# A change to a kernel

A Trainium2 kernel in raw Bass. Each change is traced through the code before it is run; then its result is given, and at the end why.

## The inputs

From the reference program:

~~~python
D_MODEL = 1024
BATCH = 1
SEQ = 512
DEPTH = 1
CHUNK = 64
N_PREV_CHUNKS = 8
BAND_CHUNKS = N_PREV_CHUNKS + 1
N_HEADS = 16
HEAD_DIM = 64
D_ATTN = N_HEADS * HEAD_DIM
D_CONV = D_MODEL
CONV_WIDTH = 3
MAX_REL = 256
D_FF = 4 * D_MODEL
N_BRANCHES = 2
EPS = 1e-6
NEG_INF = -1e30
DEPTH_2 = 2
F32 = jnp.float32
N_MIXERS = 4
GRID_W = 64
MEM_LEN = 256
NORM_EPS = 1e-6
ATT_HEADS = 16
ATT_KV_HEADS = 4
ATT_HEAD_DIM = D_MODEL // ATT_HEADS
ATT_Q_W = ATT_HEADS * ATT_HEAD_DIM
ATT_KV_W = ATT_KV_HEADS * ATT_HEAD_DIM
ROPE_THETA = 10000.0
WINDOW = 128
ATT_BLOCK = 128
NA_ROWS_MAX = 8
NA_COLS = 16
NA_QCOLS = 16
NA_KCOLS = NA_QCOLS + NA_COLS
X_HEADS = 4
X_HEAD_DIM = 128
X_W = X_HEADS * X_HEAD_DIM
HG_KEY_DIM = 128
HG_HEADS = D_MODEL // HG_KEY_DIM
HG_VAL_DIM = D_MODEL // HG_HEADS
HG_W = HG_HEADS * HG_KEY_DIM
HG_CHUNK = 16
SSM_INNER = 2 * D_MODEL
SSM_HEAD_DIM = 64
SSM_HEADS = SSM_INNER // SSM_HEAD_DIM
SSM_GROUPS = 8
SSM_HEADS_PER_GROUP = SSM_HEADS // SSM_GROUPS
def setup_inputs(seed=0):
    out = dict(first_inputs(seed))
    for name, value in second_inputs(seed + 1).items():
        if name != "x":
            out[name + "_2"] = value
    return out
def setup_inputs(seed=0):
    import zlib
    import numpy as np
    out = dict(_drawn_inputs(seed))
    spreads = {}
    factors = {'q_norm_g': 8.0,
     'k_norm_g': 8.0,
     'conv_b': 4.901,
     'b_gate': 8.0,
     'mem_norm_g_2': 4.602,
     'a_sink_2': 8.0,
     'b_lb_logits_2': 60.632,
     'ffn_conv_b_2': 4.283,
     'b_norm_g_2': 8.0}
    for name, (base, spread) in spreads.items():
        noise = np.random.default_rng([zlib.crc32(name.encode()), seed]).standard_normal(out[name].shape)
        drawn = base * np.exp(spread * noise) if base else spread * noise
        out[name] = jnp.asarray(drawn.astype(out[name].dtype))
    for name, factor in factors.items():
        out[name] = (out[name] * factor).astype(out[name].dtype)
    return out
~~~

## The kernel

This version passes the check below. Parts that the changes do not touch are left out, as marked.

~~~python
import itertools
from contextlib import ExitStack
import numpy as np
import concourse.bass as bass
from concourse import mybir
F32 = mybir.dt.float32
F32R = mybir.dt.float32r
ALU = mybir.AluOpType
ACT = mybir.ActivationFunctionType
P = 128
T = 512
D = 1024
DT = D // P
# ... lines 14 to 17 left out
RING = 6
SLOT_TILES = 8
# ... lines 20 to 70 left out
class Stage:
    def __init__(self, name, cbs, kt, first_slot, first_cb, prev):
        self.name, self.cbs, self.kt = name, cbs, kt
        self.first_slot, self.first_cb, self.prev = first_slot, first_cb, prev
        self.slots = cbs * kt // SLOT_TILES
        self.lead = name in LEAD
        self.free = None
    def made(self, c):
        if self.lead and c < BANKS:
            return self.first_slot + BANKS * self.kt // SLOT_TILES
        if self.kt % SLOT_TILES == 0:
            return c * (self.kt // SLOT_TILES) + self.first_slot + self.kt // SLOT_TILES
        return self.first_slot + ((c + 1) * self.kt - 1) // SLOT_TILES + 1
def place_accumulators(stages, names):
    last, turn = {}, 0
    for name in names:
        st = stages[name]
        st.banks, st.before = [], []
        for c in range(MEM // P if name.startswith("memv") else st.cbs):
# ... lines 90 to 96 left out
            st.banks.append(bank)
# ... lines 98 to 104 left out
    def wait(self):
        if self.last is not None:
            self.eng.wait_ge(*self.last)
    def __call__(self, ins, sem=None):
        sem = self.own if sem is None else sem
# ... lines 110 to 115 left out
class Joined:
    def __init__(self, first, tiles, second):
        self.first, self.tiles, self.second = first, tiles, second
    def __getitem__(self, index):
        _, k, cols = index
        return self.first[:, k, cols] if k < self.tiles else self.second[:, k - self.tiles, cols]
class Unit:
    def __init__(self, q, k, width, bias, scale, sink, v, out_part, out_cols, last, dst, bank, blocks, at=0, heads_bias=None):
# ... lines 124 to 126 left out
        self.heads_bias, self.bank, self.at, self.blocks = heads_bias, bank, at, blocks
def build(nc, stream, x_in, mem_in, consts_in, rope_in, params_in, masks_in, ext_in, out):
    stages = {}
# ... lines 130 to 138 left out
    with ExitStack() as ctx:
        def sem(name):
            return ctx.enter_context(nc.semaphore(name))
        KB = 1024
# ... lines 143 to 145 left out
        w_raw = sb("w_raw", [RING, D], 0)
# ... lines 147 to 157 left out
        small = {}
# ... lines 159 to 165 left out
        for i, name in enumerate(["zero", "k_g8", "eps_d", "eps_q", "eps_v", "root_warm"]):
# ... lines 167 to 219 left out
        y_all = sb("y_all", [DT, T], 64 * KB)
# ... lines 221 to 244 left out
        acc = [ctx.enter_context(nc.psum_tensor(f"acc{i}", [P, T], F32)) for i in range(BANKS)]
        ps_s = [ctx.enter_context(nc.psum_tensor(f"ps_s{i}", [P, T], F32)) for i in range(2)]
        ps_t = ctx.enter_context(nc.psum_tensor("ps_t", [P, T], F32))
        ps_o = ctx.enter_context(nc.psum_tensor("ps_o", [P, T], F32))
# ... lines 249 to 254 left out
        loaded = [sem(f"loaded{i}") for i in range(RING)]
        bias_in = [sem(f"bias_in{i}") for i in range(2)]
        zero_made = sem("zero_made")
# ... lines 258 to 263 left out
        for s in stages.values():
            s.free = sem(f"free_{s.name}")
        place_accumulators(stages, [name for name, _, _ in STAGES if name not in TOKENS])
        banks = [*acc, *ps_s, ps_o, ps_t]
        SCORE_BANKS = [4, 5, 2, 3]
        dve_own = sem("dve_own")
# ... lines 270 to 272 left out
        h_ready = sem("h_ready")
# ... lines 274 to 293 left out
        u_squared = sem("u_squared")
        u_hi_made = sem("u_hi_made")
        hid_made = sem("hid_made")
        hid_hi_made = sem("hid_hi_made")
        y_sq = sem("y_sq")
        y_sq_used = sem("y_sq_used")
        y_sum = sem("y_sum")
        y6_made = sem("y6_made")
        ya_made = sem("ya_made")
        ya_sq = sem("ya_sq")
        ya_sum = sem("ya_sum")
# ... lines 305 to 310 stand in the diff
        y_rstd = sem("y_rstd")
        rms_ready = sem("rms_ready")
        rms_used = sem("rms_used")
        vt_done = sem("vt_done")
        v_ready = sem("v_ready")
        rope_half = sem("rope_half")
        s_ready = sem("s_ready")
        s_used = sem("s_used")
        p_ready = sem("p_ready")
        pn_ready = sem("pn_ready")
        pt_made = sem("pt_made")
# ... lines 322 to 363 left out
        for pair in range(HEADS // 2):
            for t, parity in itertools.product(range(BLOCKS), range(2)):
                h, off = 2 * pair + parity, HEAD_DIM * parity
                cols, last = slice(t * P, (t + 1) * P), parity == 1 and t == BLOCKS - 1
# ... lines 368 to 382 left out
        for layer in range(2):
            for h in range(X_HEADS):
                for t in range(BLOCKS):
                    units_x[layer].append(Unit(
                        q=xq[:, h, t * P:(t + 1) * P], k=mem_k[layer][:, h, :], width=MEM, bias=small["zero"][:].to_broadcast([P, MEM]),
# ... lines 388 to 397 left out
        for name, i, turn_, counts in SIDE:
            for count in counts:
                for _ in range(count):
# ... lines 401 to 404 left out
        after = lambda turn_: turn_ + (turn_ % TURN != TURN - 1)
# ... lines 406 to 409 left out
        HEAD_TILES = [0, 8, 18, 26, 36, 40]
        b_in_turn = lambda j: next(i for i, end in enumerate(B_IN_CUT) if end >= (j + 1) * DT)
        TOKEN_BANKS = [0, 1, 2, 3, 4, 5, 6, 0, 1, 2, 3, 4, 5, 6, 0, 1, 2, 3, 4, 5, 7, 6, 0, 1]
        token_bank = [banks[i] for i in TOKEN_BANKS]
        def token_free(i):
            before = [j for j in range(i) if TOKEN_BANKS[j] == TOKEN_BANKS[i]]
            return (stages[TOKENS[before[-1] // BLOCKS]].free, before[-1] % BLOCKS + 1) if before else None
        def token_made(i):
            g, b = divmod(i, BLOCKS)
            st = stages[TOKENS[g]]
            return (tok_made, (BLOCKS - 1) * g + b + 1) if b < BLOCKS - 1 else (slot_done, st.first_slot + st.slots)
# ... lines 421 to 426 stand in the diff
        ACT_SLOTS = range(stages["b_in"].first_slot + 11, stages["b_out"].first_slot + 7)
        block = ctx.enter_context(nc.Block())
        @block.sync
# ... lines 430 to 437 stand in the diff
            sp.dma_start(masks_f32[:], masks_in).then_inc(masks_loaded, 16)
            with sp.Fori(1, n_slots // RING, 1) as it:
                for s in range(RING):
                    sp.wait_ge(slot_done, it * RING + (s + 1 - RING))
                    sp.dma_start(w_raw[:, s, :], stream[bass.ds(it * RING + s, 1)].rearrange("a p n -> p (a n)"))\
                        .then_inc(loaded[s], 16)
            for b in range(BLOCKS):
                for first in (0, DT // 2):
                    cols, tiles = slice(b * P, (b + 1) * P), slice(first, first + DT // 2)
                    sp.wait_ge(last_x, DT * b + first + DT // 2)
                    sp.dma_start(out[:, tiles, cols], x_res[:, tiles, cols]).then_inc(stored, 16)
            sp.wait_ge(stored, 16 * 2 * BLOCKS)
        @block.gpsimd
        def _(pool):
            def split(slot):
                s = slot % RING
                pool.wait_ge(loaded[s], 16 * (slot // RING + 1))
                raw = w_raw[:, s, :]
# ... lines 456 to 459 left out
                else:
                    hi_done, first = hi_made, 2 * (slot - len(ACT_SLOTS) * (slot > ACT_SLOTS[0]))
                    for half in (slice(0, D // 2), slice(D // 2, D)):
                        nc.gpsimd.tensor_copy(hi[:, half], raw[:, half]).then_inc(hi_made, 1)
                parts = 2 if slot < 2 else 4
                for i in range(parts):
                    part = slice(i * D // parts, (i + 1) * D // parts)
                    end = i + 1 == parts or 2 * (i + 1) == parts
                    pool.wait_ge(hi_done, first + 1 + 2 * i // parts)
                    nc.gpsimd.tensor_tensor(lo[:, part], raw[:, part], f32(hi[:, part]), ALU.subtract).then_inc(
                        low_quarter if not end else split_made if i + 1 == parts else low_half, 1)
            nc.gpsimd.memset(small["zero"][:], 0.0).then_inc(zero_made, 1)
# ... lines 472 to 478 stand in the diff
                split(slot)
        @block.tensor
        def _(pe):
            n = {"sq": 0, "y": 0, "rms": 0, "v": 0, "unit": 0, "o": 0, "copied": 0, "h": 0, "x": 0}
            t_free = []
            def out_free():
                if n["copied"]:
                    pe.wait_ge(o_copied, n["copied"])
                if n["o"]:
                    pe.wait_ge(o_taken, n["o"])
            def take_t(sem_, value):
# ... lines 490 to 500 left out
            def bank_free(st, c):
                if st.before[c] is not None:
                    before, i = st.before[c]
                    pe.wait_ge(before.free, i + 1)
                elif st.name == "conv":
                    pe.wait_ge(stages["v1"].free, c + 3)
# ... lines 507 to 511 left out
            def products(st, c, x_hi, x_lo, ready=None):
                bank_free(st, c)
                for k in range(st.kt):
                    tile = c * st.kt + k
                    if tile % SLOT_TILES == 0:
                        pe.wait_ge(split_made, st.first_slot + tile // SLOT_TILES + 1)
                    if ready is not None:
                        ready(k)
                    three_passes(st, banks[st.banks[c]][:], (st.first_slot + tile // SLOT_TILES) % RING,
                                 tile % SLOT_TILES, x_hi, x_lo, k, T)
            def lead_step(st, k, x_hi, x_lo, cols=T, done=1):
                for c in range(BANKS):
# ... lines 524 to 526 left out
                    if tile % SLOT_TILES == 0:
                        pe.wait_ge(split_made, st.first_slot + tile // SLOT_TILES + 1)
                    three_passes(st, banks[st.banks[c]][:, 0:cols], (st.first_slot + tile // SLOT_TILES) % RING,
                                 tile % SLOT_TILES, x_hi, x_lo, k, cols, done)
            def half_lead(st, k, half, border, first):
                cols = HALVES[half]
                made, ready, at = (x_hi_made, h_ready, first) if half else (xa_made, ha_ready, SPLIT * border)
                if k % 2 == 0:
                    pe.wait_ge(split_made, st.first_slot + k // 2 + 1)
                pe.wait_ge(made, at + k + 1)
                s, t = (st.first_slot + k // 2) % RING, BANKS * (k % 2)
                for c in range(BANKS):
                    if k == 0 and half == 0:
                        bank_free(st, c)
                    ps = banks[st.banks[c]][:, cols]
# ... lines 542 to 544 left out
                for c in range(BANKS):
                    mm = nc.tensor.matmul(banks[st.banks[c]][:, cols], w_hi[:, s, t + c, :], h_lo[:, k, cols], start=False, stop=False)
                if half and k % 2:
                    mm.then_inc(slot_done, 1)
            def border_lead(st, border):
                first = n["h"]
                half_lead(st, 0, 0, border, first)
                border_sums()
                half_lead(st, 1, 0, border, first)
                border_rstd()
                half_lead(st, 2, 0, border, first)
                for k in range(SPLIT):
                    half_lead(st, k, 1, border, first)
                for k in range(SPLIT, st.kt):
                    pe.wait_ge(h_ready, first + k + 1)
# ... lines 560 to 566 left out
            def block_tiles(st, first, end, x_hi, x_lo, cols=T, done=1):
                for tile in range(first, end):
# ... lines 569 to 571 left out
                    if tile % SLOT_TILES == 0:
                        pe.wait_ge(split_made, st.first_slot + tile // SLOT_TILES + 1)
                    mm = three_passes(st, banks[st.banks[c]][:, 0:cols], (st.first_slot + tile // SLOT_TILES) % RING,
# ... lines 575 to 588 left out
            def sum_square(i, tiles, ones, cols=T, sq=square):
# ... lines 590 to 593 left out
                nc.tensor.matmul(ps_t[:, 0:cols], ones, sq[:, n["sq"] % sq.shape[1], 0:cols],
                                 start=(i == 0), stop=(i == tiles - 1)).then_inc(sq_used, 1)
# ... lines 596 to 608 left out
            def transpose_v(st, c, src, blocks=BLOCKS):
                n["v"] += 1
                take_t(v_ready, n["v"])
                pe.wait_ge(st.free, c + 1)
# ... lines 613 to 615 left out
            def scores(units, j):
# ... lines 617 to 622 left out
                for u in pair:
                    nc.tensor.matmul(banks[u.bank][:, u.at:u.at + u.width], u.q, u.k, start=True, stop=True).then_inc(s_ready, 1)
            def attention(units, p, p_t, also, begun=False):
                u0 = n["unit"]
                def turn_both(j):
                    take_t(pt_ready, u0 + 2 * j + 2)
                    pe.wait_ge(pn_ready, u0 + 2 * j + 2)
                    for i in range(2):
                        src = p[:, (u0 + 2 * j + i) % P_BUFS, units[2 * j].first:]
                        for b in range(2):
                            cols = slice((2 * i + b) * P, (2 * i + b + 1) * P)
# ... lines 634 to 643 left out
                def weigh(turn_):
# ... lines 645 to 647 left out
                    if units is units1 and turn_ == 0:
                        pe.wait_ge(stages["v1"].free, BLOCKS)
# ... lines 650 to 654 left out
                    for at, (lane, b, i) in enumerate(order):
                        g = groups[lane]
                        first, end = (0, len(g)) if i is None else (i, i + 1)
                        cols = slice((b - g[0].blocks[0]) * P, (b - g[0].blocks[0] + 1) * P)
                        mm = nc.tensor.matmul(
                            ps_o[g[0].out_part:g[0].out_part + rows, g[first].out_cols[0]:g[end - 1].out_cols[1]].rearrange("p (u n) -> p u n", n=P),
# ... lines 661 to 687 left out
            def tokens(g, x_hi, x_lo, ready, then):
                st = stages[TOKENS[g]]
                for s in range(st.slots):
                    slot = st.first_slot + s
                    pe.wait_ge(split_made, slot + 1)
                    for b in range(BLOCKS):
                        i, cols = g * BLOCKS + b, slice(b * P, (b + 1) * P)
                        if s == 0 and token_free(i) is not None:
                            pe.wait_ge(*token_free(i))
                        if s == 0 and token_bank[i] is ps_t:
                            take_t(st.free, b + 1)
# ... lines 699 to 723 left out
            def turn_tokens(g, at):
                if at in (2, 4, 6, 8):
                    b = at // 2 - 1
                    i = g * BLOCKS + b
                    take_t(qk_ready, i + 1)
                    pe.wait_ge(stages[TOKENS[g]].free, b + 1)
                    for c in range(BANKS):
                        cols = slice(c * P, (c + 1) * P)
                        mm = nc.tensor.transpose(ps_t[:, cols], qk_tok[:, i % 2, cols], const("ident"))
                    mm.then_inc(qk_turned, 1)
            def first_scores(at):
                if at in (3, 7):
# ... lines 736 to 741 stand in the diff
                tokens(g, h_hi, h_lo, None, lambda at, g=g: turn_tokens(g - 1, at))
            tokens(5, h_hi, h_lo, None, first_scores)
            conv_st = stages["conv"]
            attention(units1, probs, probs_t, {
                i: [lambda i=i: block_tiles(conv_st, CONV_TILES * i, CONV_TILES * (i + 1), h_hi, h_lo)] for i in range(len(units1))}, True)
            looped(stages["gate"], 4, h_hi, h_lo)
            st = stages["proj"]
            for c in range(st.cbs):
                if c % 2 == 0:
                    products(st, c, o_hi1, o_lo1, ready=waits_for(o_ready, 0) if c == 0 else None)
# ... lines 752 to 754 left out
            for half in range(2):
                looped(stages[f"up{half}"], 4, up_hi, up_lo, ready=waits_for(h_ready, n["h"]), then=early_norm)
# ... lines 757 to 763 left out
            def half_zero(half):
                nc.tensor.matmul(ps_t[:, 2 * half:2 * half + 2], const("ones"), small["zero"][:].to_broadcast([P, 2]), start=True, stop=False)
            def half_rstd(half, bank):
                for b in (2 * half, 2 * half + 1):
                    mm = nc.tensor.matmul(bank[:, b * P:(b + 1) * P], rstd[:, b:b + 1].to_broadcast([P, P]), const("ident"), start=True, stop=True)
                return mm
            def half_tiles(st, first, end, half, x_hi, x_lo):
                cols = HALVES[half]
                bank = ps_s[1] if half else banks[st.banks[DT - 1]]
                for k in range(first, end):
# ... lines 774 to 776 left out
                    if k == 0 or tile % SLOT_TILES == 0:
                        pe.wait_ge(split_made, st.first_slot + tile // SLOT_TILES + 1)
                    at, t = (st.first_slot + tile // SLOT_TILES) % RING, tile % SLOT_TILES
# ... lines 780 to 785 left out
            def last_block(st, x_hi, x_lo, sq):
                tiles = st.kt
                half_tiles(st, 0, tiles - 3, 0, x_hi, x_lo)
                n["rms"] += 1
                n["y"] += 1
                border.update(st=st, sq=sq[:, (DT - 1) % 2, :])
# ... lines 792 to 795 left out
                half_tiles(st, tiles - 3, tiles, 0, x_hi, x_lo).then_inc(ya_made, 1)
                pe.wait_ge(s_used, n["unit"])
                out_free()
                half_tiles(st, 0, 3, 1, x_hi, x_lo)
                pe.wait_ge(ya_sq, n["y"])
                half_sums(border["sq"], 0, True).then_inc(ya_sum, 1)
                half_tiles(st, 3, 6, 1, x_hi, x_lo)
                pe.wait_ge(ra_used, n["y"])
                half_rstd(0, ps_o).then_inc(ya_rstd, 1)
                half_tiles(st, 6, tiles, 1, x_hi, x_lo)
            def border_sums():
                half_zero(1)
                half_sums(rstd_in, 1, False)
# ... lines 809 to 815 stand in the diff
            border = {}
            def last_slot(st, s, blocks):
                slot = st.first_slot + s
                pe.wait_ge(split_made, slot + 1)
                for b in blocks:
                    cols = slice(b * P, (b + 1) * P)
                    if s == 0 and st.name == "last0":
                        bank_free(st, b)
                    for half in range(2):
                        k = 2 * s + half
                        if b == 0 and st.name == "last0":
                            pe.wait_ge(hid_ready, FF2 + k + 1)
                        hi, lo = (w[:, slot % RING, BANKS * half:BANKS * (half + 1), :].rearrange("p t n -> p (t n)") for w in (w_hi, w_lo))
                        out_ = banks[st.banks[b]][:]
# ... lines 830 to 836 left out
            def last_turn(b):
                for half in range(2):
                    bank = banks[stages["last0"].banks[2 * (b % 2) + half]]
# ... lines 840 to 896 left out
            lead(st, h_hi, h_lo, waits_for(h_ready, n["h"]), both_norms)
# ... lines 898 to 903 left out
            pe.wait_ge(st.free, XQ_FIRST - 1)
            def mem_values(st, first, end):
                for i in range(first, end):
                    k, b = divmod(i, MEM // P)
                    slot = st.first_slot + k // 2
# ... lines 909 to 913 left out
                    out_, cols = banks[st.banks[b]][:], slice(b * P, (b + 1) * P)
# ... lines 915 to 920 left out
            def side_step(name, i):
# ... lines 922 to 925 left out
                else:
                    if name == "memk0" and i < DT:
                        pe.wait_ge(h_ready, 3 * DT + i + 1)
# ... lines 929 to 932 left out
            def mem_ready():
                pe.wait_ge(stages["a_in"].free, stages["a_in"].cbs)
                for name in ("memk0", "memv0"):
                    pe.wait_ge(stages[name].free, len(stages[name].banks))
# ... lines 937 to 981 left out
            pe.wait_ge(st.free, X_HEADS + 2)
# ... lines 983 to 985 left out
            def head_scores(h, part):
                qd, grow = (hg_qd_f, hg_qd_b), (hg_grow_f, hg_grow_b)
                def own(d, bank):
                    for b in range(BLOCKS):
                        cols = slice(b * P, (b + 1) * P)
                        mm = nc.tensor.matmul(bank[:, cols], grow[d][:, cols], qd[d][:, cols], start=True, stop=True)
                    mm.then_inc(hg_st, 1)
                def level(i, bank):
                    for b in range(BLOCKS):
                        cols = slice(b * P, (b + 1) * P)
# ... lines 996 to 1001 left out
                if part == 0:
# ... lines 1003 to 1007 left out
                    own(0, ps_s[0])
                elif part == 1:
                    pe.wait_ge(hg_k[1], h + 1)
                    level(0, ps_s[1])
                    pe.wait_ge(hg_s, 5 * h + 1)
                    level(1, ps_s[0])
                else:
                    pe.wait_ge(hg_s, 5 * h + 2)
                    level(2, ps_s[1])
                    pe.wait_ge(hg_s, 5 * h + 3)
                    own(1, ps_s[0])
# ... lines 1019 to 1023 left out
            def head_updates(h, d):
                bank = ps_s[1 - d]
# ... lines 1026 to 1038 left out
            def head_out(h):
                pe.wait_ge(hg_chain, h + 1)
                out_free()
                for b in range(BLOCKS):
                    cols = slice(b * P, (b + 1) * P)
# ... lines 1044 to 1048 left out
                    for i, (left, right) in enumerate(parts):
                        mm = nc.tensor.matmul(ps_o[:, cols], left, right, start=(i == 0), stop=(i == len(parts) - 1))
# ... lines 1051 to 1091 left out
        def _(act):
# ... lines 1093 to 1099 left out
            def post_norm(st, sq=square):
                for i in range(DT):
# ... lines 1102 to 1105 left out
                    if i < DT - 1:
                        act.wait_ge(st.free, i + 1)
                        nc.scalar.activation(sq[:, i % 2, :] if i else ps_t[:], y_all[:, i, :], ACT.Square).then_inc(y_sq, 1)
# ... lines 1109 to 1111 left out
                nc.scalar.activation(sq[:, (DT - 1) % 2, HALVES[0]], banks[st.banks[DT - 1]][:, HALVES[0]], ACT.Square).then_inc(ya_sq, 1)
# ... lines 1113 to 1122 left out
            def x_half(i, gain, dst=None):
                nc.scalar.activation(h_hi[:, i, :] if dst is None else dst, x_res[:, i, :], ACT.Copy, scale=gain(i)).then_inc(x_hi_made, 1)
# ... lines 1125 to 1133 left out
            def attention(units, p, p_t, also, between=None):
# ... lines 1135 to 1149 left out
                def take(i):
# ... lines 1151 to 1154 left out
                    nc.scalar.activation(p_t[:, b, turned(i):turned(i) + u.width], ps_t[:, 0:u.width], ACT.Copy).then_inc(pt_ready, 1)
                def take_both(j):
# ... lines 1157 to 1160 left out
                    nc.scalar.activation(p_t[:, b:b + 2, turned(2 * j):turned(2 * j) + T // 2], ps_t[:].rearrange("p (u n) -> p u n", u=2), ACT.Copy).then_inc(pt_ready, 2)
# ... lines 1162 to 1174 left out
                def out_of(j):
                    if units[2 * j + 1].last:
                        act.wait_ge(pv_done, u0 + 2 * j + 2)
                        nc.scalar.activation(units[2 * j + 1].dst, ps_o[:], ACT.Copy).then_inc(o_copied, 1)
# ... lines 1179 to 1195 left out
            for part, (first, end) in enumerate(zip(X_CUTS[:-1], X_CUTS[1:])):
# ... lines 1197 to 1199 left out
                for i in range(first, end):
                    nc.scalar.activation(h_hi[:, i, :], x_res[:, i, :], ACT.Copy, scale=param("norm1_g", i)).then_inc(x_hi_made, 1)
# ... lines 1202 to 1210 left out
            def tok_roots(i):
                cols = slice(8 * (i % 2), 8 * (i % 2) + 8)
# ... lines 1213 to 1216 left out
            def take_tokens(i):
                g, b = divmod(i, BLOCKS)
                act.wait_ge(qk_turned, i + 1)
                nc.scalar.activation(qk[:, BANKS * g:BANKS * (g + 1), b * P:(b + 1) * P], ps_t[:].rearrange("p (c n) -> p c n", n=P),
                                     ACT.Copy, scale=param("q_g") if g < 2 else small["k_g8"][:]).then_inc(qk_ready, 1)
            def take_values(g):
                for b in range(BLOCKS):
                    act.wait_ge(*token_made(BLOCKS * g + b))
                    nc.scalar.activation(v_tok1[:, b, T * (g - 4):T * (g - 3)], token_bank[BLOCKS * g + b][:], ACT.Copy,
                                         scale=small["rstd_tok"][:, b:b + 1]).then_inc(stages[TOKENS[g]].free, 1)
# ... lines 1227 to 1239 left out
            for c in range(2 * DT):
                act.wait_ge(stages["gate"].free, c + 1)
                nc.scalar.activation(gates[:, c, :], gates[:, c, :], ACT.Tanh, scale=0.5,
                                     bias=small["half_gate_b"][:, c:c + 1]).then_inc(gate_ready, 1)
            st, gain = stages["out"], lambda i: param("norm2_g", i)
            for i in range(DT):
                act.wait_ge(st.free, i + 1)
                if i == 0:
                    x_half(0, gain, x0_hi[:, 0, :])
                x_square(i)
            for i in range(1, DT):
                x_half(i, gain)
            x_root()
            for i in range(2 * HALF):
                t_ = u_tmp[:, i % 2, :]
                act.wait_ge(stages[f"up{i // HALF}"].free, i % HALF + 1)
# ... lines 1256 to 1259 left out
                nc.scalar.activation(u_hi[:, i % HALF, :], t_, ACT.Copy).then_inc(u_hi_made, 1)
# ... lines 1261 to 1263 left out
            def gelus(layer):
                for i in range(FF2):
# ... lines 1266 to 1269 left out
                    nc.scalar.activation(hid_hi[:, i, :], t_, ACT.Copy).then_inc(hid_hi_made, 1)
            def next_input(st, gain, sq=square):
                first = DT * n["next"]
                def first_half(i):
                    act.wait_ge(xa_ready, SPLIT * (n["y"] - 1) + i + 1)
                    nc.scalar.activation(h_hi[:, i, HALVES[0]], x_res[:, i, HALVES[0]], ACT.Copy, scale=gain(i)).then_inc(xa_made, 1)
                n["next"] += 1
                first_half(0)
                first_half(1)
                act.wait_ge(slot_done, st.made(DT - 1))
                nc.scalar.activation(sq[:, (DT - 1) % 2, HALVES[1]], ps_s[1][:, HALVES[1]], ACT.Square).then_inc(y_sq, 1)
                first_half(2)
# ... lines 1282 to 1287 stand in the diff
                        nc.scalar.activation(h_hi[:, i, HALVES[1]], x_res[:, i, HALVES[1]], ACT.Copy, scale=gain(i)).then_inc(x_hi_made, 1)
                    else:
                        x_half(i, gain)
                    x_square(i, x_squares[:, i, :] if i else ps_t[:])
                x_root()
            for i in range(DT):
                act.wait_ge(stages["down1"].free, i + 1)
                x_half(i, lambda i: param("norm_g", i))
                x_square(i)
            act.wait_ge(mem_loaded, 16)
            for i in range(DT // 2):
# ... lines 1299 to 1303 left out
            for i in range(10):
# ... lines 1305 to 1308 left out
                for a in range(0, P, quarter):
                    b = a + quarter if a % HEAD_DIM == 0 else a - quarter
                    nc.scalar.activation(ps_s[i % 2][a:a + quarter, :], banks[st.banks[i]][b:b + quarter, :], ACT.Copy,
                                         scale=-size if b > a else size).then_inc(rope_half, 1)
            def mem_halves(tiles):
                for i in tiles:
                    nc.scalar.activation(mem_hi[:, i, :], mem[:, i, :], ACT.Copy, scale=param("mem_g", i)).then_inc(x_hi_made, 1)
            def take_memory(layer):
                st_ = stages[f"memv{layer}"]
                act.wait_ge(slot_done, st_.first_slot + st_.slots)
                for b in range(MEM // P):
                    nc.scalar.activation(mem_v[layer][:, b, :], banks[st_.banks[b]][:], ACT.Copy,
                                         scale=small["rstd_mem"][:, MEM + b:MEM + b + 1]).then_inc(st_.free, 1)
# ... lines 1322 to 1332 left out
            def head_act(h, j, func, done):
                if 0 <= h < HG_HEADS:
                    act.wait_ge(st.free, X_HEADS + 5 * h + j + 1)
# ... lines 1336 to 1350 left out
            def head_square(h):
                act.wait_ge(hg_o, h + 1)
                squared(ps_o[:], sq=ffn_tmp[:, 0:1, :])
# ... lines 1354 to 1361 left out
            def head_keys(h, d):
# ... lines 1363 to 1365 left out
                nc.scalar.activation([hg_ke_f, hg_ke_b][d][:].rearrange("p b n -> p (b n)"), ps_t[:], ACT.Copy).then_inc(hg_ke, 1)
# ... lines 1367 to 1382 left out
            def round_slot(h, at):
                slot = ACT_SLOTS[0] + 5 * h + at
                if slot in ACT_SLOTS:
                    s = slot % RING
                    act.wait_ge(loaded[s], 16 * (slot // RING + 1))
                    hi = w_hi[:, s, :, :].rearrange("p t n -> p (t n)")
                    for half in (slice(0, D // 2), slice(D // 2, D)):
                        nc.scalar.activation(hi[:, half], w_raw[:, s, half], ACT.Copy).then_inc(act_hi, 1)
            def heads_hi(first, end):
                act.wait_ge(slot_done, st.first_slot + st.slots)
                for i in range(first, end):
                    act.wait_ge(hg_normed, i + 1)
                    nc.scalar.activation(o_hi3[:, X_HEADS + i, 0:T], o2[:, X_HEADS + i, :], ACT.Copy).then_inc(o_hi_made, 1)
# ... lines 1396 to 1399 left out
            for h in range(HG_HEADS):
# ... lines 1401 to 1421 left out
                nc.scalar.activation(hg_v[:].rearrange("p b n -> p (b n)"), ps_t[:], ACT.Copy).then_inc(v_ready, 1)
# ... lines 1423 to 1441 left out
            def last_square(half, b):
                bank = banks[stages[f"last{half}"].banks[b]][:]
# ... lines 1444 to 1446 left out
            for b in range(BLOCKS):
                if b < BLOCKS - 1:
                    act.wait_ge(last_made, b + 1)
                else:
                    act.wait_ge(slot_done, stages["last0"].first_slot + stages["last0"].slots)
                last_square(0, b)
                nc.scalar.activation(last_y[:, b, :], banks[stages["last0"].banks[b]][:], ACT.Copy).then_inc(last_taken, 1)
            nc.scalar.activation(small["root_warm"][:], small["eps_d"][:], ACT.Sqrt)
            act.wait_ge(last_pre, 1)
            for b in range(BLOCKS):
# ... lines 1457 to 1464 left out
                nc.scalar.activation(last_o[:, b % 2, 0, :], last_y[:, b, :], ACT.Copy, scale=last_inv[:, b:b + 1]).then_inc(last_scaled[0], 1)
        @block.vector
        def _(dve):
            step = Order(dve, dve_own)
            n = {"y": 0, "rms": 0, "v": 0, "unit": 0, "o": 0, "x": 0, "x_hi": DT}
            def split(src, hi, lo, sem_, gain=None):
                step.wait()
                if gain is None:
# ... lines 1473 to 1475 left out
                else:
                    step(nc.vector.tensor_scalar(hi, src, gain, None, ALU.mult))
                    step.wait()
                    step(nc.vector.scalar_tensor_tensor(lo, src, gain, f32(hi), ALU.mult, ALU.subtract), sem_)
# ... lines 1480 to 1484 left out
            def layer_input(src, gain, cols=T, tiles=range(DT)):
                for i in tiles:
                    split(src[:, i, 0:cols], h_hi[:, i, 0:cols], h_lo[:, i, 0:cols], h_ready, gain(i))
            def x_rest(i, gain, dst=None, part=None):
# ... lines 1489 to 1491 left out
                step(nc.vector.scalar_tensor_tensor(h_lo[:, i, :] if dst is None else dst, x_res[:, i, :], gain(i),
                                                    f32(h_hi[:, i, :] if part is None else part), ALU.mult, ALU.subtract), h_ready)
# ... lines 1494 to 1499 left out
                    step(nc.vector.tensor_copy(rstd_in[:], square[:, 0, :]), done)
                else:
                    step(nc.vector.tensor_tensor(rstd_in[:], rstd_in[:], square[:, i % 2, :], ALU.add), done)
            def x_sums():
                for i in range(1, DT):
                    dve.wait_ge(x_sq, n["x"] + i + 1)
                    step.wait()
                    step(nc.vector.tensor_tensor(ps_t[:] if i < DT - 1 else rstd_in[:], ps_t[:], x_squares[:, i, :], ALU.add),
                         x_total if i == DT - 1 else None)
                n["x"] += DT
# ... lines 1510 to 1520 stand in the diff
                    cols = HALVES[half] if i < SPLIT else slice(0, T)
                    step(nc.vector.tensor_tensor(x_res[:, i, cols], ps_s[0][:, cols], x_res[:, i, cols], ALU.add), x_ready if half else xa_ready)
                def rest(i, half):
                    if i >= SPLIT:
                        x_rest(i, next_gain)
                        return
                    cols = HALVES[half]
                    if half:
                        n["x_hi"] += 1
                        dve.wait_ge(x_hi_made, n["x_hi"])
                    else:
                        dve.wait_ge(xa_made, SPLIT * (n["y"] - 1) + i + 1)
                    step.wait()
                    step(nc.vector.scalar_tensor_tensor(h_lo[:, i, cols], x_res[:, i, cols], next_gain(i), f32(h_hi[:, i, cols]),
                                                        ALU.mult, ALU.subtract), h_ready if half else ha_ready)
                def inverse(half, used):
                    at = slice(2 * half, 2 * half + 2)
                    step.wait()
                    step(nc.vector.reciprocal(rstd[:, at], rms[:, at]), used)
                dve.wait_ge(ra_ready, n["y"])
                inverse(0, ra_used)
                dve.wait_ge(ya_rstd, n["y"])
                scaled_y(0, 0)
                for i in range(SPLIT):
                    add(i, 0)
                    if i + 1 < SPLIT:
                        scaled_y(i + 1, 0)
# ... lines 1548 to 1554 stand in the diff
                dve.wait_ge(y_rstd, n["y"])
                scaled_y(0, 1)
# ... lines 1557 to 1564 stand in the diff
            def take(st, c, dst):
                dve.wait_ge(slot_done, st.made(c))
                step.wait()
                step(nc.vector.tensor_copy(dst, banks[st.banks[c]][:]), st.free)
            def take_y(st, sq):
                for i in range(DT):
                    if i < DT - 2:
                        take(st, i, y_all[:, i, :])
                    elif i == DT - 2:
                        dve.wait_ge(y6_made, n["y"] + 1)
                        step.wait()
                        step(nc.vector.tensor_copy(y_all[:, i, :], banks[st.banks[i]][:]), st.free)
                    if i >= 2:
                        dve.wait_ge(y_sq, DT * n["y"] + i)
                        step.wait()
# ... lines 1580 to 1586 stand in the diff
                step.wait()
                src, by = banks[st.banks[c]][:, 0:cols], rstd_of[:, 0:cols]
                if factor is None:
                    step(nc.vector.tensor_tensor(dst, src, by, ALU.mult), st.free)
                else:
                    step(nc.vector.scalar_tensor_tensor(dst, src, factor, by, ALU.mult, ALU.mult), st.free)
            def feat_v(st, c, buf, cols=T, rstd_of=rstd_in):
                if n["v"] >= 1:
                    dve.wait_ge(vt_done, n["v"])
                scaled(st, c, buf[:, c % 2, 0:cols], rstd_of=rstd_of)
            def tok_v(dst):
# ... lines 1598 to 1602 left out
            def attention(units, p, also):
                u0 = n["unit"]
                def top(i):
# ... lines 1606 to 1613 left out
                    step(nc.vector.tensor_tensor_reduce(p[:, b, u.first:u.first + u.width], banks[u.bank][:, u.at:u.at + u.width], u.bias, -u.scale,
# ... lines 1615 to 1656 left out
            for part, (first, end) in enumerate(zip(X_CUTS[:-1], X_CUTS[1:])):
                dve.wait_ge(x_loaded[part], 16)
                for i in range(first, end):
                    dve.wait_ge(x_hi_made, i + 1)
                    step.wait()
                    step(nc.vector.scalar_tensor_tensor(h_lo[:, i, :], x_res[:, i, :], param("norm1_g", i), f32(h_hi[:, i, :]),
                                                        ALU.mult, ALU.subtract), h_ready)
# ... lines 1664 to 1698 left out
            def tok_sums(i):
                cols = slice(8 * (i % 2), 8 * (i % 2) + 8)
# ... lines 1701 to 1704 left out
            def tok_norm(i):
                g, b = divmod(i, BLOCKS)
                cols = slice(8 * (i % 2), 8 * (i % 2) + 8)
# ... lines 1708 to 1714 left out
                step(nc.vector.tensor_tensor(heads(qk_tok[:, i % 2, :]), heads(token_bank[i][:]),
                                             small["head_inv"][:, cols].unsqueeze(2).to_broadcast([P, 8, HEAD_DIM]), ALU.mult),
                     stages[TOKENS[g]].free)
# ... lines 1718 to 1774 left out
            for i in range(DT):
                for b in range(2):
# ... lines 1777 to 1779 left out
                    step(nc.vector.scalar_tensor_tensor(g, g, 1.0, banks[st.banks[2 * i + b]][:], ALU.add, ALU.mult), st.free)
# ... lines 1781 to 1783 left out
            st, gain = stages["out"], lambda i: param("norm2_g", i)
            for i in range(DT):
                dve.wait_ge(slot_done, st.made(i))
                step.wait()
                step(nc.vector.scalar_tensor_tensor(x_res[:, i, :], banks[st.banks[i]][:], 0.5, x_res[:, i, :], ALU.mult, ALU.add),
                     st.free)
                if i == 0:
                    x_rest(0, gain, x0_lo[:, 0, :], x0_hi[:, 0, :])
                if i < DT - 1:
                    x_sum(i)
            x_rest(1, gain)
            x_sum(DT - 1)
            for i in range(2, DT):
                x_rest(i, gain)
# ... lines 1798 to 1802 left out
            for half in range(2):
                st = stages[f"up{half}"]
                for i in range(HALF):
                    dve.wait_ge(slot_done, st.made(i))
                    step.wait()
                    step(nc.vector.scalar_tensor_tensor(u_tmp[:, i % 2, :], banks[st.banks[i]][:], 0.0, rstd_in[:], ALU.max, ALU.mult), st.free)
# ... lines 1809 to 1812 left out
                for i in range(DT):
                    dve.wait_ge(slot_done, st.made(i))
                    step.wait()
                    step(nc.vector.tensor_tensor(x_res[:, i, :], banks[st.banks[i]][:], x_res[:, i, :], ALU.add), st.free)
# ... lines 1817 to 1852 left out
            def last_add(b):
                cols = slice(b * P, (b + 1) * P)
                for i in range(DT):
                    if i % (DT // 2) == 0:
                        dve.wait_ge(last_turned, 2 * b + i // (DT // 2) + 1)
                    bank, at = banks[stages["last0"].banks[2 * (b % 2) + i // (DT // 2)]], i % (DT // 2) * P
# ... lines 1859 to 1861 left out
            def last_blocks():
# ... lines 1863 to 1865 left out
                for b in range(BLOCKS):
# ... lines 1867 to 1872 left out
                    step(nc.vector.tensor_scalar(last_o[:, b % 2, 1, :], banks[stages["last1"].banks[b]][:], last_inv[:, b:b + 1], None, ALU.mult),
# ... lines 1874 to 1899 left out
            for c in range(XQ_FIRST):
                if c < 10:
                    dst, turned = q_win[:, c, :] if c < DT else k_win[:, c - DT, :], ps_s[c % 2][:]
                    dve.wait_ge(rope_half, 4 * (c + 1))
                    step.wait()
                    step(nc.vector.scalar_tensor_tensor(dst, banks[st.banks[c]][:], float(HEAD_DIM) ** -0.5 if c < DT else 1.0,
                                                        rope[:, 0, :], ALU.mult, ALU.mult), st.free)
# ... lines 1907 to 1916 left out
            def mem_rest(i):
# ... lines 1918 to 1920 left out
                step(nc.vector.scalar_tensor_tensor(mem_lo[:, i, :], mem[:, i, :], param("mem_g", i), f32(mem_hi[:, i, :]),
                                                    ALU.mult, ALU.subtract), h_ready)
# ... lines 1923 to 1950 left out
            small_of = lambda name, d: small[name + "_" + "fb"[d]]
# ... lines 1952 to 1959 left out
            def head_states(h):
                for d, state in enumerate([hg_state_f, hg_state_b]):
                    dve.wait_ge(hg_u, 2 * h + d + 1)
                    blk = small_of("block", d)
                    u_ = ps_s[1 - d][:, 0:(BLOCKS - 1) * P].rearrange("p (b n) -> p b n", n=P)
# ... lines 1965 to 1975 left out
            def head_sums(h):
                for d in range(2):
                    b_ = hg_in[h % 2][:, 2 + d, :]
                    way = slice(None) if d == 0 else slice(None, None, -1)
# ... lines 1980 to 1983 left out
            def head_decays(h, d):
                b_, end, near = hg_in[h % 2][:, 2 + d, :], (end_f, end_b)[d], (near_f, near_b)[d]
                step.wait()
                step(nc.vector.tensor_copy(
                    end[:, 1:3 * CHUNKS + 1].rearrange("p (l c) -> p l c", c=CHUNKS),
                    by_chunk(b_)[:, :, 0 if d else HG_CHUNK - 1].unsqueeze(1).to_broadcast([P, 3, CHUNKS])))
                for side in range(2):
                    back = d != side
                    way = slice(None, None, -1) if back else slice(None)
# ... lines 1993 to 2000 left out
                step(nc.vector.tensor_tensor(by_chunk(b_), end[:, 1:CHUNKS + 1].unsqueeze(2).to_broadcast(
# ... lines 2002 to 2009 left out
            def decayed(dst, src, d, side, level, half, done=None):
                by = near_of(d, side, level)
                if half is None:
                    src, dst, by = by_chunk(src), by_chunk(dst), by.unsqueeze(2).to_broadcast([P, CHUNKS, HG_CHUNK])
                else:
# ... lines 2015 to 2018 left out
                    by = by.rearrange("p (s x c) -> p s x c", x=2, c=m)[:, :, half].unsqueeze(3).to_broadcast(
# ... lines 2020 to 2034 left out
            def head_blocks(h):
                if h:
                    dve.wait_ge(hg_o, h)
                for d in range(2):
                    decayed(qb[d][:], qd[d][:], d, 0, 2, None)
                    before, decay, blk = near_of(d, 0, 2), small_of("decay", d), small_of("block", d)
                    at_ = slice(0 if d else BLOCK_CHUNKS - 1, None, BLOCK_CHUNKS)
                    step.wait()
                    step(nc.vector.tensor_tensor(blk[:], before[:, at_], decay[:, at_], ALU.mult))
            def head_scores(h, part):
                def keep(name, into, bank):
                    nth = ["f0", "1", "2", "3", "b0"].index(name)
                    mask = masks[:, KEEP_COLS[name]:KEEP_COLS[name] + P].unsqueeze(1).to_broadcast([P, BLOCKS, P])
# ... lines 2048 to 2050 left out
                if part == 0:
                    keep("f0", hg_s_f, ps_s[0])
                elif part == 1:
                    keep("1", hg_s_f, ps_s[1])
                    keep("2", hg_s_f, ps_s[0])
                else:
                    keep("3", hg_s_f, ps_s[1])
                    keep("b0", hg_s_b, ps_s[0])
            def head_out(h):
                dve.wait_ge(hg_rstd, h + 1)
                step.wait()
                step(nc.vector.scalar_tensor_tensor(o2[:, X_HEADS + h, :], ps_o[:], param("b_norm_g", h), ffn_tmp[:, 1, :], ALU.mult, ALU.mult),
# ... lines 2063 to 2133 left out
    half = HEAD_DIM // 2
# ... lines 2135 to 2154 left out
def layout(a):
# ... lines 2156 to 2163 left out
    cols = np.concatenate([np.arange(h * HEAD_DIM, (h + 1) * HEAD_DIM) for h in perm])
# ... lines 2165 to 2176 left out
    tiles = np.concatenate([np.asarray(o).reshape(-1, P, P) for o in order])
    at = 0
    for name, cbs, kt in STAGES:
        if name in LEAD:
            lead = tiles[at:at + BANKS * kt]
            tiles[at:at + BANKS * kt] = lead.reshape(BANKS, kt, P, P).transpose(1, 0, 2, 3).reshape(-1, P, P).copy()
        at += cbs * kt
    stream = np.ascontiguousarray(tiles.reshape(-1, SLOT_TILES, P, P).transpose(0, 2, 1, 3)).reshape(-1, P, SLOT_TILES * P)
# ... lines 2185 to 2193 left out
    return {"stream": stream, "x_in": by_tile(a["x"]), "mem_in": by_tile(a["mem_2"]), "consts_in": consts, "rope_in": rope,
# ... lines 2195 to 2205 left out
~~~

## The check

Each version is built for the chip and then run in the instruction-level simulator with its race detector on. The run must end, and the outputs must be finite and agree with the reference within bounds. A version can fail by a data race, a semaphore race, a deadlock, NaN or inf, wrong values, a read of memory that it has not written, or a refusal by the build. The simulator fills memory that was never written with NaN and refuses most reads of bytes that still belong to an earlier tile.

## Change 1, to the kernel above

~~~diff
--- before.py
+++ after.py
@@ -305,6 +305,8 @@
         ra_ready = sem("ra_ready")
         ra_used = sem("ra_used")
         ya_rstd = sem("ya_rstd")
+        yb_taken = sem("yb_taken")
+        ra_copied = sem("ra_copied")
         xa_ready = sem("xa_ready")
         xa_made = sem("xa_made")
         ha_ready = sem("ha_ready")
@@ -421,6 +423,7 @@
         LAST_SLOTS = 4
         HALVES = (slice(0, T // 2), slice(T // 2, T))
         SPLIT = 3
+        WARM = 24
         last_y = y_all[:, 0:BLOCKS, :]
         last_o = y_all[:, BLOCKS:2 * BLOCKS, :].rearrange("p (b h) n -> p b h n", b=2)
         last_sums, last_rms, last_inv = small["head_sums"], small["head_root"], small["head_inv"]
@@ -430,8 +433,9 @@
         def _(sp):
             sp.dma_start(w_raw[:, 0, :], stream[0]).then_inc(loaded[0], 16)
             for i, part in enumerate(map(slice, X_CUTS[:-1], X_CUTS[1:])):
+                if i == 3:
+                    sp.dma_start(w_raw[:, 1, :], stream[1]).then_inc(loaded[1], 16)
                 sp.dma_start(x_res[:, part, :], x_in[:, part, :]).then_inc(x_loaded[i], 16)
-            sp.dma_start(w_raw[:, 1, :], stream[1]).then_inc(loaded[1], 16)
             sp.dma_start(consts[:], consts_in).then_inc(small_in, 16)
             for s in range(2, RING):
                 sp.dma_start(w_raw[:, s, :], stream[s]).then_inc(loaded[s], 16)
@@ -472,7 +476,7 @@
             pool.wait_ge(zero_made, 1)
             held = {stages["b_out"].first_slot + 6: (hg_chain, HG_HEADS)}
             for name, tiles in {"ffn_in0": 4 * DT, "b_in": 5 * DT, "ffn_in1": 6 * DT}.items():
-                held[stages[name].first_slot + 4] = (h_ready, tiles + 2)
+                held[stages[name].first_slot + 4] = (h_ready, tiles + 6)
             for slot in range(n_slots):
                 if slot in held:
                     pool.wait_ge(*held[slot])
@@ -736,6 +740,9 @@
                     pe.wait_ge(qk_ready, 4 * BLOCKS)
                     pe.wait_ge(stages["v0"].free, BLOCKS)
                     scores(units1, at // 4)
+            pe.wait_ge(zero_made, 1)
+            for _ in range(WARM):
+                nc.tensor.matmul(ps_o[:, 0:P], small["zero"][:].to_broadcast([P, P]), small["zero"][:].to_broadcast([P, P]), start=True, stop=True)
             tokens(0, h_hi, h_lo, waits_for(h_ready, 0), first_sums)
             n["h"] += DT
             for g in range(1, 5):
@@ -809,7 +816,7 @@
                 pe.wait_ge(y_sq, DT * n["y"])
                 half_sums(border["sq"], 1, True).then_inc(y_sum, 1)
             def border_rstd():
-                pe.wait_ge(border["st"].free, DT)
+                pe.wait_ge(yb_taken, n["y"])
                 pe.wait_ge(rms_used, n["rms"])
                 half_rstd(1, ps_s[1]).then_inc(y_rstd, 1)
                 n["o"] += 1
@@ -1282,6 +1289,8 @@
                 act.wait_ge(y_sum, n["y"])
                 nc.scalar.activation(rms[:, 2:4], ps_t[:, 2:4], ACT.Sqrt, scale=1.0 / D, bias=small["eps_d"][:]).then_inc(rms_ready, 1)
                 n["rms"] += 1
+                act.wait_ge(y_rstd, n["y"])
+                nc.scalar.activation(ps_s[1][:, HALVES[0]], ps_o[:, HALVES[0]], ACT.Copy).then_inc(ra_copied, 1)
                 for i in range(DT):
                     act.wait_ge(x_ready, first + i + 1)
                     if i < SPLIT:
@@ -1510,11 +1519,13 @@
             def add_norm(st, gain, next_gain):
                 n["y"] += 1
                 n["rms"] += 1
-                spread = (ps_o, ps_s[1])
                 def scaled_y(i, half):
-                    cols = HALVES[half]
-                    step.wait()
-                    step(nc.vector.scalar_tensor_tensor(ps_s[0][:, cols], y_all[:, i, cols], gain(i), spread[half][:, cols], ALU.mult, ALU.mult),
+                    cols = HALVES[half] if i < SPLIT else slice(0, T)
+                    spread = ps_s[1] if half else ps_o
+                    if i == SPLIT:
+                        dve.wait_ge(ra_copied, n["y"])
+                    step.wait()
+                    step(nc.vector.scalar_tensor_tensor(ps_s[0][:, cols], y_all[:, i, cols], gain(i), spread[:, cols], ALU.mult, ALU.mult),
                          o_taken if i == DT - 1 and half else None)
                 def add(i, half):
                     step.wait()
@@ -1548,7 +1559,7 @@
                         rest(i, 0)
                 dve.wait_ge(y_sq, DT * n["y"])
                 step.wait()
-                step(nc.vector.tensor_copy(y_all[:, DT - 1, HALVES[1]], ps_s[1][:, HALVES[1]]), st.free)
+                step(nc.vector.tensor_copy(y_all[:, DT - 1, HALVES[1]], ps_s[1][:, HALVES[1]]), yb_taken)
                 rest(SPLIT - 1, 0)
                 dve.wait_ge(rms_ready, n["rms"])
                 inverse(1, rms_used)
@@ -1557,8 +1568,6 @@
                 for i in range(DT):
                     add(i, 1)
                     if i + 1 < DT:
-                        if i + 1 >= SPLIT:
-                            scaled_y(i + 1, 0)
                         scaled_y(i + 1, 1)
                     rest(i, 1)
                 x_sums()
@@ -1580,7 +1589,7 @@
                         step(nc.vector.tensor_tensor(ps_t[:] if i < DT - 1 else rstd_in[:], ps_t[:], sq[:, (i - 1) % 2, :], ALU.add), y_sq_used)
                 dve.wait_ge(ya_sq, n["y"] + 1)
                 step.wait()
-                step(nc.vector.tensor_copy(y_all[:, DT - 1, HALVES[0]], banks[st.banks[DT - 1]][:, HALVES[0]]))
+                step(nc.vector.tensor_copy(y_all[:, DT - 1, HALVES[0]], banks[st.banks[DT - 1]][:, HALVES[0]]), st.free)
             def scaled(st, c, dst, factor=None, rstd_of=rstd_in):
                 cols = dst.shape[-1]
                 dve.wait_ge(slot_done, st.made(c))
~~~

### Trace

1. The hunks in order.
   - New semaphores `yb_taken` and `ra_copied`, and constant `WARM = 24`.
   - SP: the load of `w_raw[:, 1, :]` moves to before x part 3.
   - Pool: the hold on slot first+4 rises from `tiles + 2` to `tiles + 6`.
   - PE: 24 matmuls on `zero` into `ps_o[:, 0:P]`.
   - PE: `border_rstd` waits on `yb_taken` instead of `st.free`.
   - ACT: a copy of `ps_o[:, HALVES[0]]` to `ps_s[1][:, HALVES[0]]`.
   - DVE: `scaled_y` becomes 512 wide for i >= 3, with a wait on `ra_copied` at i = 3.
   - DVE: the second-half copy signals `yb_taken`; separate half-0 products for i >= 3 go; the first-half copy signals `st.free`.

2. SP hunk. Slot 1 is still loaded exactly once if `i` reaches 3. The number of x parts comes from `X_CUTS`, whose value is left out. Pool waits `loaded[1]` at 16 for slot 1, and the later loop's round 1 gives 32, as before. Nothing printed makes part 3 absent, so no fault can be charged here.

3. Pool hold. Could slot first+4 be needed before `h_ready` reaches tiles + 6? A lead stage with kt = 8 on 4 banks uses 32 tiles, which is slots first+0 to first+3; `half_lead` k = 7 waits for `first_slot + 3 + 1`. DVE's `rest(i, 1)` produces eight `h_ready` increments per border, numbers tiles+1 to tiles+8. The sixth needs `x_rest(5, ...)`, which rests on `x_hi_made` and DVE's own chain, not on slot first+4. No cycle appears.

4. Warm matmuls. The writer of `zero` is Pool's memset, with `zero_made` at 1, and PE waits for 1. Both operands are SBUF step-0 views; output is 128 fp32 columns of one bank, start and stop both true. Does any later user of ps_o meet them? Token banks 6 (ps_o) are written by PE itself afterwards, and the Trainium skill's TensorE page states that matmuls start and complete in program order. Later readers wait for those later products. This hunk closes.

5. `st.free` count. Before: seven increments for i = 0..6, then the eighth on the copy of half 1. Now: seven, then the eighth on
   `tensor_copy(y_all[:, DT - 1, HALVES[0]], banks[st.banks[DT - 1]][:, HALVES[0]]), st.free)`.
   The total stays 8. Is bank `st.banks[7]` really finished then? ACT's Square of that half increments `ya_sq`, and DVE waits `ya_sq >= n["y"] + 1` before copying. Half 1 of the tile lives in `ps_s[1]`, so an early release exposes only a finished bank.

6. `yb_taken`. Border 1: DVE signals 1 after copying `ps_s[1][:, HALVES[1]]`; PE has n["y"] = 1 from `last_block` and waits 1. Border 2 gives 2 and 2. ACT's Square of the same half is covered by `border_sums`, where PE waits `y_sq` at DT * n["y"]. So `half_rstd(1, ps_s[1])` overwrites columns 256:512 only after both readers.

7. Can ACT's new wait hang? PE reaches `border_rstd` after `half_lead(st, 1, 0, ...)`, needing `xa_made` for tiles 0 and 1; ACT did both before. It also needs `rms_used`, which DVE gives after `rms_ready`, which ACT signals just before the new wait. Then `y_rstd` comes. No cycle; DVE's wait at i = 3 is met by the copy.

8. Data of the copy. `ps_o` columns 0:256 were written by `half_rstd(0, ps_o)`, before `y_rstd` in PE order. DVE's reads of ps_o for i = 0..2, half 0, precede `yb_taken` on DVE, hence precede `y_rstd`; ACT's read of ps_o is therefore alone. The release `o_taken` follows i = 7, after `ra_copied`, so PE cannot overwrite ps_o during it. For i = 3..7 DVE reads `ps_s[1][:, 0:512]`, with half 0 from ACT and half 1 from PE. Values and shapes agree with y_all and ps_s[0] at 512 columns.

9. The destination bank. What else touches `ps_s[1]` while ACT writes columns 0:256? DVE executes
   `dve.wait_ge(y_rstd, n["y"])`, then `scaled_y(0, 1)`,
   which reads `ps_s[1][:, 256:512]` on all 128 partitions. ACT executes
   `act.wait_ge(y_rstd, n["y"])`, then the copy into `ps_s[1][:, 0:256]` on all partitions.
   Both are released by the same increment. The columns are disjoint, but the bank and all four quadrants are shared. DVE next does `add(0, 1)`, `scaled_y(1, 1)`, `rest(0, 1)`, `add(1, 1)`, `scaled_y(2, 1)`; the test `if i == SPLIT` first waits at i = 3. So three reads, i = 0, 1 and 2, have no order against ACT's write.

10. Does some other wait separate them? `rest(0, 1)` waits `x_hi_made`, and ACT makes that after its copy, so `scaled_y(2, 1)` is ordered behind the copy's issue on ACT's strict FIFO. Correction to step 9: DVE's order is scaled_y(0), add(0), scaled_y(1), rest(0), so i = 0 and i = 1 stand free while i = 2 comes behind a later ACT instruction. The first read stays wholly unordered: one semaphore value releases both engines, each with about 256 columns of work, so they overlap.

11. Is that overlap a fault? The Trainium skill's PSUM page says two engines on one bank and quadrant at once raise a collision, ACT against DVE included, also at disjoint columns, with no arbitration. The surrounding code respects this: DVE waits `ya_sq` before merely reading the half that ACT is reading, and `y_sq` before copying from `ps_s[1]`. Before the change ACT did not touch `ps_s[1]` after `y_rstd`, so the conflict is new.

12. Weighing. The DMA move, hold, warm matmuls, release counts, copied values and absence of a cycle survive the printed evidence. The one open place is ACT's write into `ps_s[1]` beside DVE's `scaled_y(0, 1)` read, met at the first border and every later one. The forecast is a PSUM bank conflict reported as a race; the remaining doubt is whether disjoint columns are judged by bank.

Verdict before the run: it fails with a data race (chance of passing: 20 in 100).

### Result

The version failed with a data race.

~~~text
PsumBankConflict: PSUM bank conflict (core 0): DVE READ(ps_s1) and the earlier Activation WRITE(ps_s1) both use PSUM bank 5, partitions 0-31, and nothing orders them: the earlier instruction is Activation instruction #558 and engine DVE is only synchronized with Activation instructions through #557.
Prior Instruction I-17930 : ACT Activation wait:S[y_rstd]>=1 out=[dt.float32@ps_s1_set:[[512, 128], [1, 256]]] in=[dt.float32@ps_o_set:[[512, 128], [1, 256]], 0, 1, 0] func=ActivationFunctionType.Copy  update:S[ra_copied]++1
Current Instruction I-21094 : DVE TensorScalarPtr wait:S[rms_used]>=5 out=[dt.float32@ps_s0_set+256:[[512, 128], [1, 256]]] in=[dt.float32@y_all_127_set+256:[[4096, 128], [1, 256]], dt.float32@params_57_set+74:[[370, 128], [1, 1]], dt.float32@ps_s1_set+256:[[512, 128], [1, 256]]] op0=AluOpType.mult reverse0=False op1=AluOpType.mult reverse1=False apply_transpose=False is_tensor_scalar_addr=False is_scalar_tensor_tensor=True is_tensor_tensor_scan=False negate_second_output=False  update:S[dve_own]++1
~~~

## Trying a fix

Step 9 found this fault. PSUM bank 5 is `ps_s1`: Activation #558, the copy waiting for `y_rstd` at 1, writes columns 0:256, while DVE reads 256:512 in `scaled_y(0, 1)`. DVE must wait for `ra_copied` before that first read, which also protects `scaled_y(1, 1)`.

~~~diff
--- before.py
+++ after.py
@@ -1523,6 +1523,4 @@
                     cols = HALVES[half] if i < SPLIT else slice(0, T)
                     spread = ps_s[1] if half else ps_o
-                    if i == SPLIT:
-                        dve.wait_ge(ra_copied, n["y"])
                     step.wait()
                     step(nc.vector.scalar_tensor_tensor(ps_s[0][:, cols], y_all[:, i, cols], gain(i), spread[:, cols], ALU.mult, ALU.mult),
@@ -1565,4 +1563,5 @@
                 inverse(1, rms_used)
                 dve.wait_ge(y_rstd, n["y"])
+                dve.wait_ge(ra_copied, n["y"])
                 scaled_y(0, 1)
                 for i in range(DT):
~~~

Every second-half read of `ps_s[1]` now follows ACT's write to that bank. ACT needs only `y_rstd` for the copy; PE gives it after `yb_taken` and `rms_used`, both signalled before DVE's new wait, so no cycle arises. The counts stay one per border. The remaining risk is a second fault that this one hid, chiefly in the earlier `st.free` release or in lines left out. Chance of passing: 86 in 100.

The patched version passed the check.

The patched version passes. It cures the fault: ACT's copy now completes before the first half-1 product. It was not run on a chip. The forecast's "Every second-half read of `ps_s[1]` now follows ACT's write" is too broad: the `tensor_copy` that signals `yb_taken` still reads that half before it. The patch gives up only the overlap of the copy with the first two half-1 products and the `add(0, 1)` between them. No run tested the other hunks alone.

## Why change 1 failed

The deciding rule, from the Trainium skill's PSUM page, is one bank and one 32-partition quadrant, even for disjoint columns. Before the change no ACT access to the bank followed `y_rstd` within the border, and `y_sq` ordered ACT's earlier Square read.

A chip would be harmed if the two overlap, which is likely but not run: that page reports an error and mostly wrong data for a colliding reader.

The trace in hindsight. The forecast was right, and step 9 decided it.

Step 9's "three reads, i = 0, 1 and 2, have no order" is false. Two are free, because `rest(0, 1)` waits for `x_hi_made` before `scaled_y(2, 1)`; step 10 corrects this.

Step 11's "ACT did not touch `ps_s[1]` after `y_rstd`" is too broad. The next border's Square in `next_input` reads `ps_s[1][:, HALVES[1]]` later; the statement holds only within the border.

Step 3's "`half_lead` k = 7 waits for `first_slot + 3 + 1`" is false. In the printed `border_lead`, `half_lead` runs only for k below `SPLIT`, and its `split_made` wait is taken only for even k; the tiles from `SPLIT` on belong to the later loop.

Step 2 rested on the left-out `X_CUTS`. The result settles step 12's doubt: disjoint columns are still judged by bank. The other hunks stand in the patched version, which passes, so their doubts close for the checker.

To carry over. When a change moves a PSUM fill to a second engine, check whether its start wait also releases another engine's read or write anywhere in the same bank and quadrant. A completion wait placed before a later product leaves the earlier ones unordered unless something else orders them.
